# A change to a kernel

A Trainium2 kernel in Tile. Each change is traced through the code before it is run; then its result is given, and at the end why.

## The inputs

From the reference program:

~~~python
D_MODEL = 1024
BATCH = 1
SEQ = 256
DEPTH = 2
CHUNK = 64
Q_BLOCK = 128
SSD_HEADS = 8
SSD_HEAD_DIM = 64
SSD_WIDTH = SSD_HEADS * SSD_HEAD_DIM
SSD_GROUPS = 2
SSD_STATE = 128
SSD_CONV = 4
SSD_CHUNK = CHUNK
DIFF_HEADS = 4
DIFF_HEAD_DIM = 64
DIFF_V_DIM = 2 * DIFF_HEAD_DIM
DIFF_WIDTH = DIFF_HEADS * DIFF_V_DIM
ROT_DIM = DIFF_HEAD_DIM // 4
ROPE_THETA = 500000.0
MIX_WIDTH = SSD_WIDTH + DIFF_WIDTH
CONV_CH = SSD_WIDTH + 2 * SSD_GROUPS * SSD_STATE
QK_WIDTH = DIFF_HEADS * 2 * DIFF_HEAD_DIM
IN_SPLITS = (SSD_WIDTH, SSD_WIDTH + CONV_CH, SSD_WIDTH + CONV_CH + SSD_HEADS,
             SSD_WIDTH + CONV_CH + SSD_HEADS + QK_WIDTH,
             SSD_WIDTH + CONV_CH + SSD_HEADS + 2 * QK_WIDTH)
IN_COLS = SSD_WIDTH + CONV_CH + SSD_HEADS + 2 * QK_WIDTH + DIFF_WIDTH
D_FF = 2816
FFN_RES_WEIGHT = 0.5
DEEPNORM_ALPHA = (2 * DEPTH) ** 0.25
DEEPNORM_BETA = (8 * DEPTH) ** -0.25
N_SUB = 3
LN_EPS = 1e-5
~~~

The reference program's inputs, by name, type and shape:

~~~text
x: float32 [1, 256, 1024]
c: float32 [1, 1024]
positions: int32 [1, 256]
w_ada: float32 [2, 1024, 9216]
b_ada: float32 [2, 9216]
w_ffn_in: float32 [2, 2, 1024, 5632]
w_ffn_out: float32 [2, 2, 2816, 1024]
w_in: float32 [2, 1024, 3080]
conv_w: float32 [2, 4, 1024]
conv_b: float32 [2, 1024]
dt_bias: float32 [2, 8]
a_log: float32 [2, 8]
d_skip: float32 [2, 8]
ssd_norm_w: float32 [2, 512]
diff_lambda: float32 [2, 4, 64]
subln_w: float32 [2, 128]
w_out: float32 [2, 1024, 1024]
ln_g: float32 [2, 3, 1024]
ln_b: float32 [2, 3, 1024]
~~~

## The kernel

This version passes the check below. Parts that the changes do not touch are left out, as marked.

~~~python
import math
from contextlib import ExitStack
import numpy as np
import concourse.bass as bass
import concourse.tile as tile
from concourse import mybir
from concourse.masks import make_identity
# ... lines 8 to 13 stand in the diff
AX = mybir.AxisListType
PSUM = bass.MemoryType.PSUM
P = 128
D = 1024
KT = D // P
SEQ = 256
T = SEQ // P
DEPTH = 2
DFF = 2816
BC = 256
NB = DFF // BC
N_SUB = 3
ALPHA = (2 * DEPTH) ** 0.25
EPS = 1e-5
HEADS = 8
HD = 64
CHUNK = 64
# ... lines 31 to 39 stand in the diff
    ctx: ExitStack,
    tc: tile.TileContext,
    x_in: bass.AP,
    c_in: bass.AP,
    positions: bass.AP,
    w_ada: bass.AP,
    b_ada: bass.AP,
# ... lines 47 to 61 left out
):
    nc = tc.nc
    V, S, G, PE = nc.vector, nc.scalar, nc.gpsimd, nc.tensor
    cp = ctx.enter_context(tc.tile_pool(name="cp", bufs=1))
    wp = ctx.enter_context(tc.tile_pool(name="wp", bufs=NW))
    rp = ctx.enter_context(tc.tile_pool(name="rp", bufs=NRAW))
    hp = ctx.enter_context(tc.tile_pool(name="hp", bufs=NDEF + LAG))
    tp = ctx.enter_context(tc.tile_pool(name="tp", bufs=2))
    sm = ctx.enter_context(tc.tile_pool(name="sm", bufs=3))
# ... lines 71 to 73 left out
    def wtile(shape, name, dt=F32):
        return wp.tile([P] + list(shape), dt, tag="w", name=name)
    def mps(name):
        return pms.tile([P, 512], F32, tag="ms", name=name)
# ... lines 78 to 80 left out
        return pacc.tile([P, D], F32, tag="acc", name=name)
    def f(ap):
        return ap.bitcast(F32)
    def mm3(o, lh, ll, rh, rl, first, last):
        PE.matmul(o, lhsT=lh, rhs=rh, start=first, stop=False)
        PE.matmul(o, lhsT=lh, rhs=rl, start=False, stop=False)
        PE.matmul(o, lhsT=ll, rhs=rh, start=False, stop=last)
    def split(src, hi, lo):
        S.copy(hi, src)
        V.tensor_tensor(lo, src, f(hi), op=ALU.subtract)
    ident = cp.tile([P, P], F32, name="ident")
    make_identity(nc, ident)
    ones = cp.tile([P, P], F32, name="ones")
    G.memset(ones, 1.0)
    tri = cp.tile([P, P], F32, name="tri")
    G.affine_select(out=tri, in_=ones, compare_op=ALU.is_ge, fill=0.0, base=0,
                    pattern=[[1, P]], channel_multiplier=-1)
    gtm = cp.tile([P, P], F32, name="gtm")
    G.affine_select(out=gtm, in_=ones, compare_op=ALU.is_gt, fill=0.0, base=0,
                    pattern=[[-1, P]], channel_multiplier=1)
    neghalf = cp.tile([P, 16], F32, name="neghalf")
    G.memset(neghalf, -0.5)
    xs = cp.tile([P, T, D], F32, name="xs")
    uH = cp.tile([P, T, KT, P], F32R, name="uH")
    uL = cp.tile([P, T, KT, P], F32R, name="uL")
    def rstd(ms, n, name):
        r = sm.tile([P, 16], F32, tag="rs", name=name)
        G.tensor_tensor(r[:, :n], ms, neghalf[:, :n], op=ALU.pow)
        return r
    items = []
    pos = {"load": 0, "hi": 0, "lo": 0}
    raws, tiles, done = {}, {}, {}
    late = []
    def plan(kind, key, src):
# ... lines 115 to 155 stand in the diff
            k = pos["lo"]
            if k >= 2 * len(items):
# ... lines 158 to 175 stand in the diff
        upto(kind, key)
        return tiles.pop((kind, key))
    def flush():
# ... lines 179 to 184 stand in the diff
        nc.sync.dma_start(crow, c_in.rearrange("o (k p) -> (o k) p", p=P))
        brs = []
        for l in range(DEPTH):
# ... lines 188 to 199 stand in the diff
            bt = cp.tile([P, 72], F32, name=f"bcol{l}")
            V.tensor_copy(bt, pb[:, :72])
            bcol.append(bt)
    mods, gates, adas = {}, {}, {}
    def plan_ada(l, ch, q, pe=False):
        plan("adp" if pe else "ada", (l, ch, q), w_ada[l, q * 256:(q + 1) * 256, ch * D:(ch + 1) * D])
    def plan_mod(l, s):
        return [(l, 3 * s + w, q) for w in range(2) for q in range(4)]
    def plan_gate(l, s):
        return [(l, 3 * s + 2, q) for q in range(4)]
    def ada_step(key, raw, k):
        l, ch, q = key
        kt = 2 * q + k
        s, w = divmod(ch, 3)
        if kt == 0:
            adas[l, ch] = wtile([D], f"ada{l}_{ch}")
            if w == 2:
                G.memset(adas[l, ch], 0.0)
# ... lines 218 to 226 stand in the diff
    def adp_step(key, raw, k):
        l, ch, q = key
        kt = 2 * q + k
        s, w = divmod(ch, 3)
        if kt == 0:
            if (l, s) == (0, 0):
                adp[l, ch] = gps(f"adp{l}_{ch}")
            elif adp["free"] is None:
                two = aps(f"adp{l}_{ch}")
# ... lines 236 to 246 stand in the diff
    def adp_post(l, s, w, pa):
        ch = 3 * s + w
        cpy = wtile([512], f"adc{l}_{ch}")
        S.copy(cpy, pa)
        if w == 2:
            adp["free"] = None
            gr = wtile([D], f"gate{l}_{s}")
# ... lines 254 to 270 stand in the diff
        if w == 0:
            mods[l, s] = sm.tile([P, 2, KT], F32, tag="mod", name=f"mod{l}_{s}", bufs=3)
        md = mods[l, s]
        bc = bcol[l][:, ch * KT:(ch + 1) * KT]
        if w == 0:
            V.tensor_tensor(md[:, 0, :], pp[:, :KT], bc, op=ALU.add)
        else:
            V.scalar_tensor_tensor(md[:, 1, :], pp[:, :KT], 1.0, bc, op0=ALU.add, op1=ALU.add)
    def ada_post(l, s, w, acc):
        ch = 3 * s + w
        if w == 2:
            gr = wtile([D], f"gate{l}_{s}")
            gates[l, s] = gr
            half = 1.0 if s == 1 else 0.5
            for h in range(2):
                pp = mps(f"pg{l}_{s}_{h}")
# ... lines 287 to 350 stand in the diff
        lb = wtile([D], f"lb{l}_{s}")
        nc.sync.dma_start(lb, ln_b[l, s].partition_broadcast(P))
        slb = sm.tile([P, 1], F32, tag="slb", name=f"slb{l}_{s}", bufs=2)
        S.activation(lb, lb, AF.Identity, accum_out=slb)
        return lg, lb, slb
    def next_sub(l, s):
        if s < N_SUB - 1:
            return l, s + 1
        return (l + 1, 0) if l < DEPTH - 1 else None
# ... lines 360 to 394 stand in the diff
            for fn in table.get(i, ()):
                fn()
        return gap
    H1 = lambda: hi(1)
    H2 = lambda: hi(2)
    ST = lambda: step(1)
    def form_a(o, t, w):
        for kt in range(KT):
            wh, wl = w[kt // 4]
            mm3(o, uH[:, t, kt, :], uL[:, t, kt, :], wh[:, kt % 4, :], wl[:, kt % 4, :], kt == 0, kt == KT - 1)
    def form_b(o, w, j):
        sl = slice(j * P, (j + 1) * P)
        for kt in range(KT):
            wh, wl = w[kt // 4]
            mm3(o, wh[:, kt % 4, sl], wl[:, kt % 4, sl], uH[:, :, kt, :], uL[:, :, kt, :], kt == 0, kt == KT - 1)
    class Ffn:
# ... lines 411 to 444 left out
        def htile(self, b):
            self.hts[b] = (hp.tile([P, 2, SEQ], F32R, tag="hH", name=f"hH{self.nm}_{b}"),
                           hp.tile([P, 2, SEQ], F32R, tag="hL", name=f"hL{self.nm}_{b}"))
        def evac(self, o, name):
            sg = tp.tile([P, BC], F32, tag="sg", name="sg" + name)
# ... lines 450 to 462 left out
        def turn_a(self, t, b):
# ... lines 464 to 467 left out
            pt = mps(f"ph{self.nm}_{t}{b}")
# ... lines 469 to 477 left out
        def out_mm(self, t, b, j, halves=(0, 1)):
# ... lines 479 to 482 left out
            hH, hL = self.hts[b]
# ... lines 484 to 493 left out
        def rest(self, nxt):
            w0 = self.mark[NA]
# ... lines 496 to 511 left out
            upto("rows", f"o{self.nm}_{0}")
# ... lines 513 to 515 left out
            rows = None
            for b in range(NA, NB):
                step(self.mark[b] - pos["lo"])
                w = self.weights(b)
# ... lines 520 to 526 stand in the diff
                    step((target - pos["lo"] + 1 - j) // (2 - j))
                    o = gps(f"ob{self.nm}_{b}{j}")
                    form_b(o[:, 0:BC], w[0], j)
                    form_b(o[:, BC:2 * BC], w[1], j)
                    self.out_both(b - 1, j)
                    hf = self.evac(o, f"b{self.nm}_{b}{j}")
                    hH, hL = self.hts[b]
                    split(hf, hH[:, j, :], hL[:, j, :])
                    flush()
# ... lines 536 to 538 left out
            for h in range(2):
                for b in range(NB - NDEF, NB):
                    for j in range(2):
                        self.out_mm(1, b, j, (h,))
            if nxt is None:
                for t in range(T):
                    finish(self.l, self.s, t, self.accs[t], rows, gaps({}))
                return
# ... lines 547 to 552 stand in the diff
    nega = cp.tile([P, DEPTH * HEADS], F32, name="nega")
    dtb = cp.tile([P, DEPTH * HEADS], F32, name="dtb")
    dsk = cp.tile([P, DEPTH * HEADS], F32, name="dsk")
    def setup_mixer():
        inv = np.float32(ROPE_THETA) ** (-np.arange(8, dtype=np.float32) * np.float32(2.0) / np.float32(16))
        posi = sm.tile([P, T], I32, tag="posi", name="posi", bufs=1)
        for t in range(T):
            nc.sync.dma_start(posi[:, t:t + 1], positions[0:1, t * P:(t + 1) * P].rearrange("o p -> p o"))
        posf = sm.tile([P, T], F32, tag="posf", name="posf", bufs=1)
        V.tensor_copy(posf, posi)
        ang = sm.tile([P, T, 8], F32, tag="ang", name="ang", bufs=1)
# ... lines 564 to 566 left out
        kk = sm.tile([P, T, 8], F32, tag="kk", name="kk", bufs=1)
        V.tensor_scalar(kk, ang, inv2pi, None, op0=ALU.mult)
        V.tensor_scalar(kk, kk, MAGIC, None, op0=ALU.add)
        V.tensor_scalar(kk, kk, MAGIC, None, op0=ALU.subtract)
        c1 = 6.28125
        c2 = float(np.float32(np.float32((2 * math.pi - c1) * 2 ** 20).astype(np.int32)) / 2 ** 20)
        c3 = 2 * math.pi - c1 - c2
# ... lines 574 to 578 left out
        S.activation(sh, ang, AF.Sin, scale=0.5)
        V.tensor_tensor(sh, sh, sh, op=ALU.mult)
# ... lines 581 to 584 left out
        lt = wtile([DEPTH * 2, 2, 64], "dl")
# ... lines 586 to 589 left out
        V.tensor_scalar(dsk, dsk, 0.5, None, op0=ALU.mult)
# ... lines 591 to 594 left out
        for l in range(DEPTH):
            li = 0.8 - 0.6 * math.exp(-0.3 * l)
            V.tensor_tensor(lam_t[:, l:l + 1], le[:, 2 * l + 1:2 * l + 2], le[:, 2 * l:2 * l + 1], op=ALU.subtract)
            V.tensor_scalar(lam_t[:, l:l + 1], lam_t[:, l:l + 1], li, None, op0=ALU.subtract)
    class Mixer:
        def __init__(self, l, ada):
            self.l, self.ada = l, ada
            self.win, self.wo2d = w_in[l], w_out[l]
            self.nm = f"x{l}"
            self.w, self.o = {}, {}
            self.qk = None
        def plan_cols(self, key, c0):
            plan("cols", key + self.nm, self.win[:, c0:c0 + BC])
        def plan(self):
# ... lines 609 to 625 stand in the diff
            o = gps(f"oqk{self.nm}_{t}{i}")
            for j in range(2):
                k = 2 * i + j
                if k not in self.w:
                    self.w[k] = take("cols", f"qk{k}{self.nm}")
                form_a(o[:, j * BC:(j + 1) * BC], t, self.w[k])
            self.o[i, t] = o
        def evac(self, i, t):
            S.copy(self.qk[i][:, t, :], self.o.pop((i, t)))
        def start(self):
            self.qk = [wtile([T, 512], f"qk{self.nm}_{i}") for i in range(2)]
            for i in range(2):
                self.proj(i, 0)
        def gap1(self):
            return {1: [H1], 2: [lambda: self.evac(0, 0)], 3: [ST], 4: [ST]}
        def rest(self, nxt):
            mixer(self, nxt)
    def mixer(mx_, nxt):
        l, qk, nm = mx_.l, mx_.qk, mx_.nm
# ... lines 645 to 670 left out
        def turn_qk(i, t):
            pt = mps(f"pqk{nm}_{i}{t}")
# ... lines 673 to 685 left out
        def xbc_evac(b):
            o = xo.pop(b)
            for j in range(2):
                ct = 2 * b + j
                oj = o[:, j * BC:(j + 1) * BC]
                ca = tp.tile([P, SEQ], F32, tag="sg", name=f"ca{nm}_{ct}")
                S.activation(ca, oj, AF.Identity, scale=cv[:, 3, ct:ct + 1], bias=cv[:, 4, ct:ct + 1])
                for sft in range(1, 4):
                    V.scalar_tensor_tensor(ca[:, sft:], oj[:, :SEQ - sft], cv[:, 3 - sft, ct:ct + 1], ca[:, sft:],
                                           op0=ALU.mult, op1=ALU.add)
                th = tp.tile([P, SEQ], F32, tag="hf", name=f"th{nm}_{ct}")
# ... lines 697 to 704 stand in the diff
        dth = sm.tile(bcs, F32, tag="dth", name="dth" + nm, bufs=1)
        def hb(row):
            return row[:, l * HEADS:(l + 1) * HEADS].unsqueeze(1).broadcast_to(bcs)
# ... lines 708 to 718 stand in the diff
            V.scalar_tensor_tensor(da, dx, -1.0, dx, op0=ALU.mult, op1=ALU.max)
            de = sx("de")
            S.activation(de, da, AF.Exp, scale=-1.0)
            return dx, de
        def dt_finish(dx, de):
            dd = sx("dd")
            V.tensor_scalar(dd, de, 2.0, None, op0=ALU.add)
# ... lines 726 to 735 left out
            V.scalar_tensor_tensor(dt, dd, 2.0, dx, op0=ALU.mult, op1=ALU.add)
            V.tensor_tensor(aa, dt, hb(nega), op=ALU.mult)
            V.tensor_scalar(dth, dt, 0.5, None, op0=ALU.mult)
        zv = {}
        def tok_mm(n, t):
            if n not in mx_.w:
                mx_.w[n] = [take("cols", f"{n}{i}{nm}") for i in range(2)]
            o = gps(f"o{n}{nm}_{t}")
            for i in range(2):
                form_a(o[:, i * BC:(i + 1) * BC], t, mx_.w[n][i])
            if t == T - 1:
# ... lines 747 to 756 stand in the diff
            if t == 0:
                sc = aps(f"sc{nm}_0").rearrange("p (j h k) -> p j h k", j=2, h=4)
                scv = [sc[:, 0], sc[:, 1]]
            else:
                scv = [aps(f"sc{nm}_1{j}").rearrange("p (h k) -> p h k", h=4) for j in range(2)]
            at[t] = scv
            for j in range(2):
                for h in range(4):
                    PE.matmul(scv[j][:, h, :], lhsT=qT[64 * j:64 * j + 64, h, t * P:(t + 1) * P],
                              rhs=kT[64 * j:64 * j + 64, h, 0:nk], start=True, stop=True)
        def softmax(t):
            nk = (t + 1) * P
            scv = at[t]
            pr = [wtile([4, nk], f"pr{nm}_{t}{j}") for j in range(2)]
            mx = sm.tile([P, 8], F32, tag="mx", name=f"mx{nm}_{t}", bufs=2)
            ssum = sm.tile([P, 8], F32, tag="ss", name=f"ss{nm}_{t}", bufs=2)
            for j in range(2):
                V.memset(scv[j][0:CHUNK, :, nk - CHUNK:nk], -1e30)
                V.tensor_reduce(mx[:, 4 * j:4 * j + 4], scv[j], axis=AX.X, op=ALU.max)
                V.tensor_scalar(mx[:, 4 * j:4 * j + 4], mx[:, 4 * j:4 * j + 4], -0.125, None, op0=ALU.mult)
                for h in range(4):
                    S.activation(pr[j][:, h, :], scv[j][:, h, :], AF.Exp, bias=mx[:, 4 * j + h:4 * j + h + 1],
                                 scale=0.125, accum_out=ssum[:, 4 * j + h:4 * j + h + 1])
            at[t] = pr, ssum
        def combine(t):
            pr, ssum = at[t]
            V.reciprocal(ssum, ssum)
            V.tensor_scalar(ssum[:, 4:8], ssum[:, 4:8], lam_t[:, l:l + 1], None, op0=ALU.mult)
            for h in range(4):
                V.tensor_scalar(pr[1][:, h, :], pr[1][:, h, :], ssum[:, 4 + h:5 + h], None, op0=ALU.mult)
                V.scalar_tensor_tensor(pr[0][:, h, :], pr[0][:, h, :], ssum[:, h:h + 1], pr[1][:, h, :],
                                       op0=ALU.mult, op1=ALU.add)
            at[t] = pr[0]
        def turn_a(t):
            aT = wtile([T, 4, P], f"aT{nm}_{t}")
            for kt in range(t + 1):
                pt = mps(f"paT{nm}_{t}{kt}")
                for h in range(4):
                    PE.transpose(pt[:, h * P:(h + 1) * P], at[t][:, h, kt * P:(kt + 1) * P], ident)
                S.copy(aT[:, kt], pt.rearrange("p (h k) -> p h k", h=4))
            at[t] = aT
        def av(t, vt):
            aT = at.pop(t)
# ... lines 800 to 808 stand in the diff
            V.tensor_scalar(so, so, 1.0 / P, EPS, op0=ALU.mult, op1=ALU.add)
            r = rstd(so, 4, f"ro{nm}_{t}")
            y = yc(t, 1)
            for h in range(4):
                V.scalar_tensor_tensor(y[:, h * P:(h + 1) * P], po[:, h * P:(h + 1) * P], r[:, h:h + 1], sbw,
                                       op0=ALU.mult, op1=ALU.mult)
        gm = None
        ecs = sm.tile([P, 16], F32, tag="ecs", name="ecs" + nm, bufs=1)
        def h3(ap):
            return ap.rearrange("p (h d) -> p h d", h=HEADS)
# ... lines 819 to 837 left out
        xk = wtile([T, 512], "xk" + nm)
        def turn_x(t):
            pt = mps(f"pxs{nm}_{t}")
# ... lines 841 to 850 left out
        def seg(t):
            am = ssd[t]
            mt = wtile([HEADS, P], f"mt{nm}_{t}")
            for g in range(2):
                ps = mps(f"pse{nm}_{t}{g}")
                for h in range(4):
                    PE.matmul(ps[:, h * P:(h + 1) * P], lhsT=am[:, 4 * g + h, :], rhs=tri, start=True, stop=True)
                S.activation(mt[:, 4 * g:4 * g + 4, :], ps.rearrange("p (h k) -> p h k", h=4), AF.Exp)
            ssd[t] = mt
        def seg_mul(t):
            mt = ssd[t]
            for g in range(2):
# ... lines 863 to 875 stand in the diff
        def y_mm(t):
            mt = ssd.pop(t)
            pd = mps(f"pd{nm}_{t}")
# ... lines 879 to 891 stand in the diff
            sy = sm.tile([P, 2], F32, tag="sy", name=f"sy{nm}_{t}")
            for g in range(2):
                gs = slice(g * 256, (g + 1) * 256)
                S.activation(zt[:, gs], yv[:, gs], AF.Square, accum_out=sy[:, g:g + 1])
            V.tensor_scalar(sy, sy, 0.25 / 256.0, EPS, op0=ALU.mult, op1=ALU.add)
            r = rstd(sy, 2, f"ry{nm}_{t}")
            y = yc(t, 0)
            for g in range(2):
                gs = slice(g * 256, (g + 1) * 256)
                V.scalar_tensor_tensor(y[:, gs], yv[:, gs], r[:, g:g + 1], snw[:, gs], op0=ALU.mult, op1=ALU.mult)
        def to_feature(t, half):
            y = yc(t, half)
            pt = mps(f"py{nm}_{t}{half}")
            for k in range(4):
                PE.transpose(pt[:, k * P:(k + 1) * P], y[:, k * P:(k + 1) * P], ident)
            split(pt.rearrange("p (k c) -> p k c", k=4), uH[:, t, 4 * half:4 * half + 4, :],
                  uL[:, t, 4 * half:4 * half + 4, :])
        wo = {}
        accs = {}
        def proj(t, half):
            if t not in accs:
                accs[t] = aps(f"acc{nm}_{t}")
            for k in range(4 * half, 4 * half + 4):
                if k // 2 not in wo:
                    wo[k // 2] = take("rows", f"w{k // 2}{nm}")
                wh, wl = wo[k // 2][k % 2]
                for h in range(2):
                    cs = slice(h * 512, (h + 1) * 512)
                    mm3(accs[t][:, cs], uH[:, t, k, :], uL[:, t, k, :], wh[:, cs], wl[:, cs],
                        half == 1 and k == 4, half == 0 and k == 3)
        def cols(n):
            upto("cols", n + nm)
        mx_.proj(0, 1)
        pcv = mps("pcv" + nm)
        PE.transpose(pcv[:, :40], cvr, ident[:40, :40])
        V.tensor_copy(cv.rearrange("p a b -> p (a b)"), pcv[:, :40])
        V.tensor_scalar(snw, snw, 0.5, None, op0=ALU.mult)
        V.tensor_scalar(sbw, sbw, 1.0 - lam_init, None, op0=ALU.mult)
        split(wdt, wdh, wdl)
# ... lines 931 to 944 stand in the diff
        xbc_mm(2)
# ... lines 946 to 1010 stand in the diff
    subs = []
# ... lines 1012 to 1019 stand in the diff
    for sub in subs:
        sub.plan()
        sub.plan_rest()
    setup_cond()
    pts = [first_stats(t) for t in range(T)]
    step(n0)
    flush()
    setup_mixer()
    hi(2)
    modulate(0, 0, 0, pts[0], gaps({}))
    subs[0].start()
# ... lines 1031 to 1036 left out
def kernel(**inputs):
# ... lines 1038 to 1044 left out
    for name in _INS:
        a = _np.ascontiguousarray(inputs[name])
        arrays[f"in_{name}_dram"] = a
        args.append(nc.dram_tensor(f"in_{name}_dram", a.shape, _mybir.dt.from_np(a.dtype), kind="ExternalInput").ap())
    for i, (shape, dtype) in enumerate(_OUTS):
        dt = _mybir.dt.from_np(_np.dtype(dtype))
        args.append(nc.dram_tensor(f"out_{i}_dram", shape, dt, kind="ExternalOutput").ap())
# ... lines 1052 to 1056 left out
~~~

## The check

Each version is built for the chip and then run in the instruction-level simulator with its race detector on. The run must end, and the outputs must be finite and agree with the reference within bounds. A version can fail by a data race, a semaphore race, a deadlock, NaN or inf, wrong values, a read of memory that it has not written, or a refusal by the build. The simulator fills memory that was never written with NaN and refuses most reads of bytes that still belong to an earlier tile. Tile gives a tile its slot at its first write; tiles of one tag take their slots in the order in which the code first writes them, while other ready work may be reordered; a deadlock over slots is found when the kernel is built.

## Change 1, to the kernel above

~~~diff
--- before.py
+++ after.py
@@ -8,6 +8,7 @@
 from concourse._compat import with_exitstack
 F32 = mybir.dt.float32
 F32R = mybir.dt.float32r
+BF16 = mybir.dt.bfloat16
 I32 = mybir.dt.int32
 AF = mybir.ActivationFunctionType
 ALU = mybir.AluOpType
@@ -31,9 +32,12 @@
 ROPE_THETA = 500000.0
 Z0, X0, DT0, Q0, K0, V0 = 0, 512, 1536, 1544, 2056, 2568
 NA = 2
-NDEF = 3
-NW = 26
-NRAW = 4
+NDEF = 4
+NW = 27
+NRAW = 8
+AHEAD = 8
+DIRECT = False
+PRE = 4
 LAG = 1
 @with_exitstack
 def kernel_body(
@@ -115,41 +119,41 @@
         done[kind, key] = 2 * len(items) + 2
         items.append((kind, key, src))
     def issue_loads(upto):
-        while pos["load"] < min(upto, len(items)):
-            kind, key, src = items[pos["load"]]
-            shape = [P, KT, BC] if kind == "cols" else [P, 2, D]
-            raw = rp.tile(shape, F32, tag="raw", name=f"raw_{key}")
-            nc.sync.dma_start(raw, src.rearrange("(k p) c -> p k c", p=P))
-            raws[pos["load"]] = raw
+        while pos["load"] < min(upto, 2 * len(items)):
+            n = pos["load"]
+            i, h = divmod(n, 2)
+            kind, key, src = items[i]
+            half = src.rearrange("(h k p) c -> h p k c", h=2, p=P)[h]
+            raw = rp.tile([P, 4, BC] if kind == "cols" else [P, 1, D], F32, tag="raw", name=f"raw_{key}_{h}")
+            nc.sync.dma_start(raw, half)
+            raws[n] = raw if kind == "cols" else raw[:, 0, :]
             pos["load"] += 1
+    sel4 = cp.tile([P, 4], F32, name="sel4")
+    G.affine_select(out=sel4, in_=ones[:, 0:4], compare_op=ALU.is_equal, fill=0.0, base=0,
+                    pattern=[[-32, 4]], channel_multiplier=1)
+    sel2 = cp.tile([P, 2], F32, name="sel2")
+    G.tensor_tensor(sel2, sel4[:, 0:2], sel4[:, 2:4], op=ALU.add)
     sel = []
     for h in range(2):
         sl = cp.tile([P, P], F32, name=f"sel{h}")
-        G.memset(sl, 0.0)
-        G.memset(sl[32 * h:32 * h + 2, :], 1.0)
-        G.memset(sl[64 + 32 * h:65 + 32 * h, :], 1.0)
+        V.tensor_scalar(sl, ones, sel2[:, h:h + 1], None, op0=ALU.mult)
         sel.append(sl)
-    def raw_half(n):
-        i, h = divmod(n, 2)
-        kind = items[i][0]
-        return raws[i][:, 4 * h:4 * h + 4, :] if kind == "cols" else raws[i][:, h, :]
     def hi_step():
         n = pos["hi"]
         i, h = divmod(n, 2)
         kind, key, _ = items[i]
         if kind in ("ada", "adp"):
             return False
-        issue_loads(i + 1)
-        shape = [4, BC] if kind == "cols" else [D]
-        hi = wtile(shape, f"h{key}_{h}", F32R)
-        lo = wtile(shape, f"l{key}_{h}", F32R)
-        tiles.setdefault((kind, key), []).append((hi, lo))
-        S.copy(hi, raw_half(n))
+        issue_loads(n + 1)
+        ht = wtile([4, BC] if kind == "cols" else [D], f"h{key}_{h}", F32R)
+        lt = wtile([4, BC] if kind == "cols" else [D], f"l{key}_{h}", F32R)
+        tiles.setdefault((kind, key), []).append((ht, lt))
+        keep(S.copy(ht, raws[n]), "a")
         pos["hi"] += 1
         return True
     def hi(n):
         for _ in range(n):
-            if pos["hi"] >= 2 * len(items) or pos["hi"] >= 2 * pos["load"] or not hi_step():
+            if pos["hi"] >= 2 * len(items) or pos["hi"] >= pos["load"] or not hi_step():
                 return
     def step(n=1):
         for _ in range(n):
@@ -158,18 +162,27 @@
                 return
             i, h = divmod(k, 2)
             kind, key, _ = items[i]
-            issue_loads(i + 1)
+            issue_loads(k + 1)
             if kind in ("ada", "adp"):
                 pos["hi"] = max(pos["hi"], k + 1)
-                (ada_step if kind == "ada" else adp_step)(key, raw_half(k), h)
+                (ada_step if kind == "ada" else adp_step)(key, raws.pop(k), h)
             else:
                 if pos["hi"] <= k:
                     hi_step()
                 ht, lt = tiles[kind, key][h]
-                V.tensor_tensor(lt, raw_half(k), f(ht), op=ALU.subtract)
+                keep(V.tensor_tensor(lt, raws.pop(k), f(ht), op=ALU.subtract), "v")
             pos["lo"] += 1
-            if h == 1:
-                issue_loads(i + 1 + NRAW)
+            issue_loads(k + 1 + AHEAD)
+    behind = {}
+    def mark(v=None, a=None):
+        if v is not None:
+            behind["v"] = v.ins.name
+        if a is not None:
+            behind["a"] = a.ins.name
+    def keep(ins, e):
+        if e in behind:
+            tc.add_manual_dep(ins.ins, behind[e], mybir.DependencyInfo(
+                mybir.DependencyClass.NoSync, mybir.DependencyReason.DATA), reason="order of issue")
     def upto(kind, key):
         step(done[kind, key] - pos["lo"])
     def take(kind, key):
@@ -179,6 +192,7 @@
         while late:
             late.pop(0)()
     cT = cp.tile([P, KT], F32, name="cT")
+    cw = cp.tile([P, KT, 32], F32, name="cw")
     bcol = []
     def setup_cond():
         crow = tp.tile([KT, P], F32, tag="row8", name="crow", bufs=1)
@@ -188,12 +202,13 @@
             br = tp.tile([72, P], F32, tag=f"brow{l}", name=f"br{l}", bufs=1)
             brs.append(br)
             nc.sync.dma_start(br, b_ada[l].rearrange("(r p) -> r p", p=P))
-        for t in range(T):
-            nc.sync.dma_start(xs[:, t, :], x_in[0, t * P:(t + 1) * P, :])
-        issue_loads(NRAW)
+        nc.sync.dma_start(xs[:, 0, :], x_in[0, 0:P, :])
+        issue_loads(AHEAD)
+        nc.sync.dma_start(xs[:, 1, :], x_in[0, P:2 * P, :])
         pc = mps("pc")
         PE.transpose(pc[:, :KT], crow, ident[:KT, :KT])
         S.activation(cT, pc[:, :KT], AF.Silu)
+        V.tensor_copy(cw, cT.unsqueeze(2).broadcast_to([P, KT, 32]))
         for l in range(DEPTH):
             pb = mps(f"pb{l}")
             PE.transpose(pb[:, :72], brs[l], ident[:72, :72])
@@ -218,9 +233,9 @@
                 nc.sync.dma_start(adas[l, ch][0:1, :], b_ada[l, ch * D:(ch + 1) * D].unsqueeze(0))
         acc = adas[l, ch]
         if kt == 0 and w < 2:
-            V.tensor_scalar(acc, raw, cT[:, 0:1], None, op0=ALU.mult)
+            keep(V.tensor_scalar(acc, raw, cT[:, 0:1], None, op0=ALU.mult), "v")
         else:
-            V.scalar_tensor_tensor(acc, raw, cT[:, kt:kt + 1], acc, op0=ALU.mult, op1=ALU.add)
+            keep(V.scalar_tensor_tensor(acc, raw, cT[:, kt:kt + 1], acc, op0=ALU.mult, op1=ALU.add), "v")
         if kt == KT - 1:
             late.append(lambda: ada_post(l, s, w, adas.pop((l, ch))))
     adp = {"free": None}
@@ -236,11 +251,16 @@
                 adp[l, ch], adp["free"] = two[:, 0:512], two[:, 512:1024]
             else:
                 adp[l, ch], adp["free"] = adp["free"], None
-            V.memset(adp[l, ch], 0.0)
+            if w == 2:
+                gb = hp.tile([33, 512], F32, tag="hL", name=f"gb{l}_{ch}")
+                adp["bias"] = gb
+                for h in range(2):
+                    c0 = ch * D + h * 512
+                    nc.sync.dma_start(gb[32 * h:32 * h + 1, :], b_ada[l, c0:c0 + 512].unsqueeze(0))
         pa = adp[l, ch]
         for h in range(2):
             j = 32 * (2 * k + h)
-            PE.matmul(pa[j:j + 1, :], lhsT=cT[:, kt:kt + 1], rhs=raw[:, h * 512:(h + 1) * 512],
+            PE.matmul(pa[j:j + 32, :], lhsT=cw[:, kt, :], rhs=raw[:, h * 512:(h + 1) * 512],
                       start=(q == 0), stop=(q == 3), tile_position=(0, j))
         if kt == KT - 1:
             late.append(lambda: adp_post(l, s, w, adp.pop((l, ch))))
@@ -254,17 +274,15 @@
             gates[l, s] = gr
             half = 1.0 if s == 1 else 0.5
             for h in range(2):
-                c0 = ch * D + h * 512
-                nc.sync.dma_start(cpy[32 * h + 1:32 * h + 2, :], b_ada[l, c0:c0 + 512].unsqueeze(0))
-            for h in range(2):
                 pp = mps(f"pg{l}_{s}_{h}")
-                PE.matmul(pp, lhsT=sel[h], rhs=cpy, start=True, stop=True)
+                PE.matmul(pp, lhsT=sel[h], rhs=cpy, start=True, stop=False)
+                PE.matmul(pp, lhsT=ones[32 * h:32 * h + 1, :], rhs=adp["bias"][32 * h:32 * h + 1, :],
+                          start=False, stop=True)
                 V.tensor_scalar(gr[:, h * 512:(h + 1) * 512], pp, 1.0, half, op0=ALU.add, op1=ALU.mult)
             return
         pp = mps(f"pm{l}_{ch}")
-        for k in range(KT):
-            PE.matmul(pp[:, k:k + 1], lhsT=cpy[:, (k % 4) * P:(k % 4 + 1) * P], rhs=sel[k // 4][:, 0:1],
-                      start=True, stop=True)
+        for k in range(4):
+            PE.matmul(pp[:, k:8:4], lhsT=cpy[:, k * P:(k + 1) * P], rhs=sel2, start=True, stop=True)
         mod_cols(l, s, w, pp)
     def mod_cols(l, s, w, pp):
         ch = 3 * s + w
@@ -287,64 +305,80 @@
                 PE.matmul(pp, lhsT=ones, rhs=acc[:, h * 512:(h + 1) * 512], start=True, stop=True)
                 V.tensor_scalar(gr[:, h * 512:(h + 1) * 512], pp, 1.0, half, op0=ALU.add, op1=ALU.mult)
             return
+        pr = mps(f"pr{l}_{ch}")
+        for j in range(4):
+            PE.matmul(pr[32 * j:32 * j + 32, 0:256], lhsT=ones[:, 0:32], rhs=acc[:, j * 256:(j + 1) * 256],
+                      start=True, stop=True, tile_position=(0, 32 * j))
+        cpy = wtile([256], f"adc{l}_{ch}")
+        S.copy(cpy, pr[:, 0:256])
         pp = mps(f"pm{l}_{ch}")
-        for k in range(KT):
-            PE.matmul(pp[:, k:k + 1], lhsT=acc[:, k * P:(k + 1) * P], rhs=ones[:, 0:1], start=True, stop=True)
+        for k in range(2):
+            PE.matmul(pp[:, k:8:2], lhsT=cpy[:, k * P:(k + 1) * P], rhs=sel4, start=True, stop=True)
         mod_cols(l, s, w, pp)
     HALF = (slice(0, 512), slice(512, 1024))
-    def add2(a2, name):
-        nm_ = sm.tile([P, 1], F32, tag="nm", name="nm" + name)
-        V.tensor_scalar(nm_, a2[:, 0:1], a2[:, 1:2], -1.0 / D, op0=ALU.add, op1=ALU.mult)
-        return nm_
-    def sum_sq(src, nmean, junk, name):
+    junk = cp.tile([P, 512], BF16, name="junk")
+    def neg_mean(total, name, other=None):
+        m = sm.tile([P, 2], F32, tag="nm", name="nm" + name)
+        if other is None:
+            V.tensor_scalar(m[:, 0:1], total, -1.0 / (32 * D), None, op0=ALU.mult)
+        else:
+            V.tensor_scalar(m[:, 0:1], total, other, -1.0 / (32 * D), op0=ALU.add, op1=ALU.mult)
+        V.tensor_scalar(m[:, 1:2], m[:, 0:1], 32.0, None, op0=ALU.mult)
+        return m
+    def sum_sq(src, m, name):
         ss = sm.tile([P, 2], F32, tag="css", name="ss" + name)
         for h in range(2):
-            S.activation(junk[:, HALF[h]], src[:, HALF[h]], AF.Square, bias=nmean, accum_out=ss[:, h:h + 1])
+            mark(a=S.activation(junk, src[:, HALF[h]], AF.Square, bias=m[:, 0:1], scale=1.0 / 32,
+                                accum_out=ss[:, h:h + 1]))
         return ss
     def rstd_of(ss, name):
-        ve = sm.tile([P, 2], F32, tag="ve", name="ve" + name)
-        V.tensor_scalar(ve[:, 0:1], ss[:, 0:1], ss[:, 1:2], 1.0 / D, op0=ALU.add, op1=ALU.mult)
-        V.tensor_scalar(ve[:, 1:2], ve[:, 0:1], EPS, None, op0=ALU.add)
-        return rstd(ve[:, 1:2], 1, "r" + name)
-    def standardise(l, s, t, nmean, ss, gap, turn):
+        ve = sm.tile([P, 1], F32, tag="ve", name="ve" + name)
+        V.tensor_scalar(ve, ss[:, 0:1], ss[:, 1:2], EPS, op0=ALU.add, op1=ALU.add)
+        return rstd(ve, 1, "r" + name)
+    def standardise(l, s, t, m, ss, gap, turn):
         nm = f"m{l}_{s}_{t}"
         r = rstd_of(ss, nm)
         gap(3)
-        xn = wtile([D], "xn" + nm)
         pts = []
         for h in range(2):
-            V.tensor_scalar(xn[:, HALF[h]], xs[:, t, HALF[h]], nmean[:, 0:1], r[:, 0:1], op0=ALU.add, op1=ALU.mult)
+            xn = tp.tile([P, 512], F32, tag="u", name=f"xn{nm}_{h}")
+            mark(V.tensor_scalar(xn, xs[:, t, HALF[h]], m[:, 1:2], r[:, 0:1], op0=ALU.add, op1=ALU.mult))
             pt = turn(h)
             pts.append(pt)
             for k in range(4):
-                kk = 4 * h + k
-                PE.transpose(pt[:, k * P:(k + 1) * P], xn[:, kk * P:(kk + 1) * P], ident)
-        gap(4)
+                PE.transpose(pt[:, k * P:(k + 1) * P], xn[:, k * P:(k + 1) * P], ident)
         return pts
     def modulate(l, s, t, pts, gap):
         md = mods[l, s]
         nm = f"m{l}_{s}_{t}"
+        gap(4)
         for h in range(2):
             u = tp.tile([P, 4, P], F32, tag="u", name=f"u{nm}_{h}")
+            uh, ul = uH[:, t, 4 * h:4 * h + 4, :], uL[:, t, 4 * h:4 * h + 4, :]
             for k in range(4):
                 kk = 4 * h + k
                 src = pts[h][:, k * P:(k + 1) * P]
-                if k < 2:
-                    S.activation(u[:, k, :], src, AF.Identity, bias=md[:, 0, kk:kk + 1], scale=md[:, 1, kk:kk + 1])
-                else:
+                if DIRECT or k < 2:
+                    i = S.activation(uh[:, k, :] if DIRECT else u[:, k, :], src, AF.Identity,
+                                     bias=md[:, 0, kk:kk + 1], scale=md[:, 1, kk:kk + 1])
+                    if DIRECT:
+                        mark(a=i)
+                if DIRECT or k >= 2:
                     V.tensor_scalar(u[:, k, :], src, md[:, 1, kk:kk + 1], md[:, 0, kk:kk + 1],
                                     op0=ALU.mult, op1=ALU.add)
-            split(u, uH[:, t, 4 * h:4 * h + 4, :], uL[:, t, 4 * h:4 * h + 4, :])
+            if not DIRECT:
+                mark(a=S.copy(uh, u))
+            mark(V.tensor_tensor(ul, u, f(uh), op=ALU.subtract))
             gap(5 + h)
     def first_stats(t):
         nm = f"i{t}"
         s1 = sm.tile([P, 2], F32, tag="s1", name="s1" + nm)
         for h in range(2):
             V.tensor_reduce(s1[:, h:h + 1], xs[:, t, HALF[h]], axis=AX.X, op=ALU.add)
-        nmean = add2(s1, nm)
+        m = neg_mean(s1[:, 0:1], nm, s1[:, 1:2])
         two = aps("pt" + nm)
-        ss = sum_sq(xs[:, t, :], nmean, two, nm)
-        return standardise(0, 0, t, nmean, ss, gaps({}), lambda h: two[:, HALF[h]])
+        ss = sum_sq(xs[:, t, :], m, nm)
+        return standardise(0, 0, t, m, ss, gaps({}), lambda h: two[:, HALF[h]])
     def ln_rows(l, s):
         lg = wtile([D], f"lg{l}_{s}")
         nc.sync.dma_start(lg, ln_g[l, s].partition_broadcast(P))
@@ -360,35 +394,34 @@
     def finish(l, s, t, acc, rows, gap):
         lg, lb, slb = rows
         nm = f"p{l}_{s}_{t}"
-        fg = wtile([D], "fg" + nm)
+        x = xs[:, t, :]
         gap(0)
         s1 = sm.tile([P, 2], F32, tag="s1", name="s1" + nm)
         for h in range(2):
             hs = HALF[h]
-            V.tensor_tensor(fg[:, hs], acc[:, hs], gates[l, s][:, hs], op=ALU.mult)
-            V.scalar_tensor_tensor(fg[:, hs], xs[:, t, hs], ALPHA, fg[:, hs], op0=ALU.mult, op1=ALU.add,
-                                   accum_out=s1[:, h:h + 1])
-        nmean = add2(s1, nm)
-        ss = sum_sq(fg, nmean, acc, nm)
+            V.tensor_tensor(acc[:, hs], acc[:, hs], gates[l, s][:, hs], op=ALU.mult)
+            mark(V.scalar_tensor_tensor(x[:, hs], x[:, hs], ALPHA, acc[:, hs], op0=ALU.mult, op1=ALU.add,
+                                        accum_out=s1[:, h:h + 1]))
+        m = neg_mean(s1[:, 0:1], nm, s1[:, 1:2])
+        ss = sum_sq(x, m, nm)
         sq = sm.tile([P, 1], F32, tag="sq1", name="sq" + nm)
-        V.scalar_tensor_tensor(fg, fg, nmean[:, 0:1], lg, op0=ALU.add, op1=ALU.mult, accum_out=sq)
+        mark(V.scalar_tensor_tensor(acc, x, m[:, 1:2], lg, op0=ALU.add, op1=ALU.mult, accum_out=sq))
         r = rstd_of(ss, nm)
         gap(1)
         nx = next_sub(l, s)
         if nx is None:
             for hs in HALF:
-                V.scalar_tensor_tensor(xs[:, t, hs], fg[:, hs], r[:, 0:1], lb[:, hs], op0=ALU.mult, op1=ALU.add)
-                nc.sync.dma_start(out[0, t * P:(t + 1) * P, hs], xs[:, t, hs])
+                V.scalar_tensor_tensor(x[:, hs], acc[:, hs], r[:, 0:1], lb[:, hs], op0=ALU.mult, op1=ALU.add)
+                nc.sync.dma_start(out[0, t * P:(t + 1) * P, hs], x[:, hs])
             return
-        n2 = sm.tile([P, 2], F32, tag="n2", name="n2" + nm)
-        V.tensor_scalar(n2[:, 0:1], sq, r[:, 0:1], slb[:, 0:1], op0=ALU.mult, op1=ALU.add)
-        V.tensor_scalar(n2[:, 1:2], n2[:, 0:1], -1.0 / D, None, op0=ALU.mult)
+        n2 = sm.tile([P, 1], F32, tag="n2", name="n2" + nm)
+        V.tensor_scalar(n2, sq, r[:, 0:1], slb[:, 0:1], op0=ALU.mult, op1=ALU.add)
+        m = neg_mean(n2, "q" + nm)
         for hs in HALF:
-            V.scalar_tensor_tensor(xs[:, t, hs], fg[:, hs], r[:, 0:1], lb[:, hs], op0=ALU.mult, op1=ALU.add)
-        nmean = n2[:, 1:2]
-        ss = sum_sq(xs[:, t, :], nmean, acc, "q" + nm)
+            mark(V.scalar_tensor_tensor(x[:, hs], acc[:, hs], r[:, 0:1], lb[:, hs], op0=ALU.mult, op1=ALU.add))
+        ss = sum_sq(x, m, "q" + nm)
         gap(2)
-        pts = standardise(nx[0], nx[1], t, nmean, ss, gap, lambda h: mps(f"pt{nm}_{h}"))
+        pts = standardise(nx[0], nx[1], t, m, ss, gap, lambda h: mps(f"pt{nm}_{h}"))
         modulate(nx[0], nx[1], t, pts, gap)
     def gaps(table):
         def gap(i):
@@ -520,7 +553,7 @@
                 self.htile(b)
                 if b == NB - 1:
                     rows = ln_rows(self.l, self.s)
-                    target = done["rows", f"o{self.nm}_{b}"] + (4 if nxt else 0)
+                    target = done["rows", f"o{self.nm}_{b}"] + (PRE if nxt else 0)
                 else:
                     target = self.mark[b + 1]
                 for j in range(2):
@@ -547,6 +580,8 @@
             finish(self.l, self.s, 0, self.accs[0], rows, gaps({0: [H2], 1: [H1], 2: [ST], 3: [ST], 4: [ST], 5: [ST]}))
             nxt.start()
             finish(self.l, self.s, 1, self.accs[1], rows, gaps(nxt.gap1()))
+    fold = cp.tile([16, HEADS], F32, name="fold")
+    V.tensor_tensor(fold, ident[0:16, 0:8], ident[0:16, 8:16], op=ALU.add)
     inv2pi = 1.0 / (2.0 * math.pi)
     cs_t = cp.tile([P, T, 2, 8], F32, name="cs_t")
     lam_t = cp.tile([P, DEPTH], F32, name="lam_t")
@@ -609,17 +644,13 @@
             for i, c0 in enumerate((Q0, Q0 + BC, K0, K0 + BC)):
                 self.plan_cols(f"qk{i}", c0)
         def plan_rest(self):
-            early, ada = self.ada
-            for n, b in enumerate((2, 3, 0, 1)):
+            for b in (2, 3, 0, 1):
                 self.plan_cols(f"c{b}", X0 + b * BC)
-                for a in early[2 * n:2 * n + 2]:
-                    plan_ada(*a, pe=True)
-            for i in range(2):
-                self.plan_cols(f"v{i}", V0 + i * BC)
-            for a in ada:
+            for n in "vz":
+                for i in range(2):
+                    self.plan_cols(f"{n}{i}", (V0 if n == "v" else Z0) + i * BC)
+            for a in self.ada:
                 plan_ada(*a, pe=True)
-            for i in range(2):
-                self.plan_cols(f"z{i}", Z0 + i * BC)
             for q in (2, 3, 0, 1):
                 plan("rows", f"w{q}{self.nm}", self.wo2d[q * 256:(q + 1) * 256, :])
         def proj(self, i, t):
@@ -697,8 +728,8 @@
                 S.activation(th, ca, AF.Tanh, scale=0.5)
                 dst = (xcx if ct < 4 else xcb)[:, ct % 4, :]
                 V.scalar_tensor_tensor(dst, th, 1.0, ca, op0=ALU.add, op1=ALU.mult)
-        wdh = sm.tile([P, KT, HEADS], F32R, tag="wdh", name="wdh" + nm, bufs=1)
-        wdl = sm.tile([P, KT, HEADS], F32R, tag="wdl", name="wdl" + nm, bufs=1)
+        wdc = sm.tile([P, KT, 2 * HEADS], F32R, tag="wdc", name="wdc" + nm, bufs=1)
+        wdh, wdl = wdc[:, :, 0:HEADS], wdc[:, :, HEADS:2 * HEADS]
         bcs = [P, T, HEADS]
         dt = sm.tile(bcs, F32, tag="dt", name="dt" + nm, bufs=1)
         aa = sm.tile(bcs, F32, tag="aa", name="aa" + nm, bufs=1)
@@ -708,11 +739,15 @@
         def sx(name):
             return sm.tile(bcs, F32, tag="sx", name=name + nm, bufs=6)
         def dt_mm():
+            pf_ = mps("pdf" + nm)
+            for kt in range(KT):
+                PE.matmul(pf_[0:16, 0:SEQ], lhsT=wdc[:, kt, :], rhs=uH[:, :, kt, :], start=(kt == 0), stop=False)
+                PE.matmul(pf_[0:8, 0:SEQ], lhsT=wdh[:, kt, :], rhs=uL[:, :, kt, :], start=False, stop=(kt == KT - 1))
+            df = tp.tile([16, SEQ], F32, tag="sg", name="df" + nm)
+            S.copy(df, pf_[0:16, 0:SEQ])
             pdt = mps("pdt" + nm)
             for t in range(T):
-                for kt in range(KT):
-                    mm3(pdt[:, t * 8:(t + 1) * 8], uH[:, t, kt, :], uL[:, t, kt, :], wdh[:, kt, :], wdl[:, kt, :],
-                        kt == 0, kt == KT - 1)
+                PE.matmul(pdt[:, t * 8:(t + 1) * 8], lhsT=df[:, t * P:(t + 1) * P], rhs=fold, start=True, stop=True)
             dx = sx("dx")
             V.tensor_tensor(dx, pdt[:, :16].rearrange("p (t h) -> p t h", t=T), hb(dtb), op=ALU.add)
             da = sx("da")
@@ -747,10 +782,14 @@
                 del mx_.w[n]
             zv[n, t] = o
         ycat = {}
+        def kept(i, name):
+            return hp.tile([P, 512], F32, tag="hL" if i else "hH", name=name + nm)
+        def brief(name):
+            return tp.tile([P, 512], F32, tag="u", name=name + nm)
         def yc(t, half):
-            if t not in ycat:
-                ycat[t] = wtile([2, 512], f"yc{nm}_{t}")
-            return ycat[t][:, half, :]
+            if (t, half) not in ycat:
+                ycat[t, half] = kept(half, f"yc{t}{half}")
+            return ycat[t, half]
         at = {}
         def scores_mm(t):
             nk = (t + 1) * P
@@ -800,9 +839,9 @@
             po = mps(f"po{nm}_{t}")
             for h in range(4):
                 for kt in range(t + 1):
-                    PE.matmul(po[:, h * P:(h + 1) * P], lhsT=aT[:, kt, h, :], rhs=vt[:, kt, h * P:(h + 1) * P],
+                    PE.matmul(po[:, h * P:(h + 1) * P], lhsT=aT[:, kt, h, :], rhs=vt[kt][:, h * P:(h + 1) * P],
                               start=(kt == 0), stop=(kt == t))
-            sq = wtile([512], f"sqo{nm}_{t}")
+            sq = brief(f"sqo{t}")
             so = sm.tile([P, 4], F32, tag="so", name=f"so{nm}_{t}")
             for h in range(4):
                 S.activation(sq[:, h * P:(h + 1) * P], po[:, h * P:(h + 1) * P], AF.Square, accum_out=so[:, h:h + 1])
@@ -863,13 +902,13 @@
                 mg = mt[:, 4 * g:4 * g + 4, :]
                 V.tensor_tensor(mg, mg, gm[:, g, t, :].unsqueeze(1).broadcast_to([P, 4, P]), op=ALU.mult)
         def carry():
-            xe = wtile([512], "xe" + nm)
+            xe = brief("xe")
             V.tensor_tensor(h3(xe), h3(xd[:, 0, :]), hbc(ecs[:, 0:8]), op=ALU.mult)
             pf = mps("pf" + nm)
             for g in range(2):
                 PE.matmul(pf[:, g * 256:(g + 1) * 256], lhsT=gm[:, g, 2, :], rhs=xe[:, g * 256:(g + 1) * 256],
                           start=True, stop=True)
-            yo = wtile([512], "yo" + nm)
+            yo = brief("yo")
             V.tensor_tensor(h3(yo), h3(pf), hbc(ecs[:, 8:16]), op=ALU.mult)
             V.tensor_tensor(xk[:, 1, :], xk[:, 1, :], yo, op=ALU.add)
         yvt = []
@@ -879,13 +918,12 @@
             for h in range(HEADS):
                 PE.matmul(pd[:, h * HD:(h + 1) * HD], lhsT=mt[:, h, :], rhs=xd[:, t, h * HD:(h + 1) * HD],
                           start=True, stop=True)
-            if not yvt:
-                yvt.append(wtile([T, 512], "yv" + nm))
-            V.tensor_tensor(yvt[0][:, t, :], pd, xk[:, t, :], op=ALU.add)
+            yvt.append(kept(t, f"yv{t}"))
+            V.tensor_tensor(yvt[t], pd, xk[:, t, :], op=ALU.add)
         def gate_z(t):
             o = zv.pop(("z", t))
-            yv = yvt[0][:, t, :]
-            zt = wtile([512], f"zt{nm}_{t}")
+            yv = yvt[t]
+            zt = brief(f"zt{t}")
             S.activation(zt, o, AF.Tanh, scale=0.5)
             V.scalar_tensor_tensor(zt, zt, 1.0, o, op0=ALU.add, op1=ALU.mult)
             V.tensor_tensor(yv, yv, zt, op=ALU.mult)
@@ -931,14 +969,14 @@
         rope(0, 0)
         mx_.evac(1, 0)
         turn_qk(0, 0)
-        cols("c2")
+        step(2)
         rope(1, 0)
         mx_.proj(1, 1)
         mx_.w = {}
         turn_qk(1, 0)
         mx_.evac(0, 1)
         rope(0, 1)
-        cols("c3")
+        step(2)
         dtp = dt_mm()
         mx_.evac(1, 1)
         rope(1, 1)
@@ -946,65 +984,68 @@
         turn_qk(0, 1)
         turn_qk(1, 1)
         dt_finish(*dtp)
-        cols("c0")
+        step(2)
         xbc_evac(2)
         scores_mm(0)
         xbc_mm(3)
         softmax(0)
-        cols("c1")
+        step(2)
         xbc_evac(3)
+        scores_mm(1)
         xbc_mm(0)
         cums()
-        cols("v0")
-        flush()
+        softmax(1)
+        step(2)
         xbc_evac(0)
-        scores_mm(1)
         gm = gram()
         xbc_mm(1)
-        softmax(1)
         seg_pre(0)
         combine(0)
-        cols("v1")
+        step(2)
         xbc_evac(1)
         turn_a(0)
         seg(0)
         tok_mm("v", 0)
-        vt = wtile([T, 512], "vt" + nm)
+        vt = [kept(t, f"vt{t}") for t in range(T)]
         seg_pre(1)
         seg_mul(0)
+        step(2)
         combine(1)
-        S.copy(vt[:, 0, :], zv.pop(("v", 0)))
+        S.copy(vt[0], zv.pop(("v", 0)))
         turn_x(0)
+        step(2)
         turn_x(1)
         seg(1)
         y_mm(0)
         tok_mm("v", 1)
-        cols("z0")
         seg_mul(1)
+        cols("z1")
         turn_a(1)
-        S.copy(vt[:, 1, :], zv.pop(("v", 1)))
+        S.copy(vt[1], zv.pop(("v", 1)))
         av(0, vt)
+        tok_mm("z", 0)
         carry()
-        cols("z1")
         y_mm(1)
-        tok_mm("z", 0)
+        upto("rows", f"w2{nm}")
         flush()
         av(1, vt)
         gate_z(0)
         to_feature(0, 1)
-        upto("rows", f"w2{nm}")
+        upto("rows", f"w3{nm}")
         tok_mm("z", 1)
+        to_feature(0, 0)
+        upto("rows", f"w0{nm}")
+        proj(0, 1)
+        upto("rows", f"w1{nm}")
+        proj(0, 0)
+        rows = ln_rows(l, s)
+        gate_z(1)
         to_feature(1, 1)
-        upto("rows", f"w3{nm}")
-        gate_z(1)
-        proj(0, 1)
-        to_feature(0, 0)
-        rows = ln_rows(l, s)
-        proj(0, 0)
         to_feature(1, 0)
         proj(1, 1)
         proj(1, 0)
         step(4)
+        flush()
         finish(l, s, 0, accs[0], rows, gaps({0: [H2], 1: [H1], 2: [ST], 3: [ST], 4: [ST], 5: [ST]}))
         nxt.start()
         finish(l, s, 1, accs[1], rows, gaps(nxt.gap1()))
@@ -1012,8 +1053,9 @@
     for l in range(DEPTH):
         m = [plan_mod(l, s) for s in range(N_SUB)]
         g = [plan_gate(l, s) for s in range(N_SUB)]
-        after = plan_mod(l + 1, 0) if l + 1 < DEPTH else []
-        subs += [Ffn(l, 0, m[1] + g[0]), Mixer(l, (m[2], g[1])), Ffn(l, 2, g[2] + after)]
+        last = l + 1 == DEPTH
+        subs += [Ffn(l, 0, m[1] + (g[0] + m[2] if l == 0 else m[2])), Mixer(l, g[1]),
+                 Ffn(l, 2, g[2] + ([] if last else plan_mod(l + 1, 0) + plan_gate(l + 1, 0)))]
     for a in plan_mod(0, 0):
         plan_ada(*a, pe=True)
     n0 = 2 * len(items)
~~~

### Trace

1. Hunks in order.
- Constants: BF16 added, NDEF 3→4, NW 26→27, NRAW 4→8, plus AHEAD 8 and PRE 4.
- Loader: tag `raw` now holds one half-item (4 KiB); `raws` is indexed by half. New `sel4`, `sel2`; `sel` rebuilt.
- `keep`/`mark`: NoSync edges.
- `cw`, the order of the `xs` loads, and `adp` matmuls on 32 rows; the bias moves to `gb` (tag `hL`).
- `ada_post` and `adp_post` reductions; layer-norm statistics scaled by 1/32, with bf16 `junk`.
- `xn` in tag `u`; `finish` works in `xs` and PSUM.
- `fold`, and `dt_mm` transposed.
- Mixer tiles move to `hH`, `hL` and `u`; the mixer is reordered; the ada lists are redistributed.

2. Loader. `"(h k p) c -> h p k c"` gives 1024 = 2·4·128 rows for cols and 256 = 2·1·128 for the others, matching `[P,4,BC]` and `[P,1,D]`. Halves 0..7 load in setup. After step k, `issue_loads(k + 1 + AHEAD)` loads half k+8, for which one of the tag's slots, such as k's, must be free. Could k still be needed? `raws.pop(k)` is the last read, and `hi` for k came before it. The last trips stop at `2 * len(items)`. `hi` cannot outrun `pos["load"]`. Closed.

3. The target is always earlier in the code, so the edges make no cycle. `behind` exists before any call, and `if e in behind` skips a key that is not marked yet.

4. `adp` without its memset. Does S.copy(cpy, pa) read unwritten PSUM? j = 32·(2k+h) takes 0, 32 at kt=0 and 64, 96 at kt=1, both with q=0 and start=True. Each write covers 32 partitions × 512 columns. By the Trainium skill's PSUM page a start clears bits per bank and written quadrant, so the strips do not clear one another. All 128 rows are written. `cw` is written in `setup_cond`, before the first `step(n0)`. Closed.

5. Selectors. p − 32i = 0 keeps a one at p=32i in `sel4`. `sel2` column h has ones at 32h and 64+32h, the strips k=0 and k=1 of half h. For k=1, `pp[:, 1:8:4]` takes columns 1 and 5, which are chunks 1 and 4+1. For `ada_post`, strip j holds columns 256j..256j+255, and `pp[:, k:8:2]` receives chunk 2j+k. k=0 gives 0,2,4,6 and k=1 gives 1,3,5,7. Every start there is a single non-accumulating matmul, so clearing bits loses no data.

6. Gate bias. `gb` rows 0 and 32 are written by DMA, and only those rows are read, with `ones[32 * h:32 * h + 1, :]` on the same start partition. Could the K=1 matmul at row 32 collide with the full one in that bank? The PSUM page speaks of different row tiles of one tiling mode; here the first matmul occupies the whole array, including the row strip that the second uses. The page gives no measurement for this mix. No fault is shown, but some doubt stays.

7. Statistics. Square(x/32 − mean/32) summed over 1024 columns equals the variance, since 32² = 1024. `m[:, 1:2]` is −mean. Adding the two sums and EPS gives the right operand for the power. `junk` is bf16, but `accum_out` is fp32 `ss`, and nothing reads `junk`. Is accumulation low precision? The accumulator output is not bf16.

8. `finish`. Each VectorE instruction has one PSUM tensor (`acc`) and SBUF for the rest. `x` becomes alpha·x + acc·gate; `acc` becomes (x−mean)·lg; `x` becomes acc·r + lb. `sum_sq(x)` reads before the overwrite, and Tile tracks that. The next mean uses sq·r + slb over D. Same algebra as before.

9. `dt_mm`. Rows 0..7 hold wh·uH and rows 8..15 wl·uH; then wh·uL adds onto rows 0..7. Only kt=0 starts. The 8-row write finds bits set, so it accumulates; it leaves rows 8..15 alone. Those rows never receive stop=True, which by the skill's PSUM page has no observable effect on hardware. `fold[i,h]` is one at i=h and i=h+8, so the second matmul transposes and sums. `pf_[0:16]` is fully written before the copy.

10. Tag `hL` has NDEF+LAG = 5 slots. A mixer writes gb, vt1, yc01, yv1, yc11: five at most. `hH` gets vt0, yv0, yc00, yc10: four. The FFN holds at most four blocks, the deferred ones, and its tiles are last read before the mixer writes. `u` has two slots: xe and yo together, else one sqo or zt. No later-code release is needed.

11. Step counts. PRE 4 and four ST in `finish` cover qk0..qk3 (8 halves); gap1 adds c2 (10). Eight `step(2)` reach c3, c0, c1, v0, v1, z0, z1 and the gate's first two halves (26). Each use comes no earlier, and `take` calls `upto`. So `adp` takes its acc tile after softmax(1) has read the scores, and `flush()` after w2 releases it before `proj`.

12. Tag `w`, 27 slots. At `nxt.start`: 16 for qk weights, 2 qk, gate, lg, lb make 21; c2 makes 25. At z1: 16 weights, two pr, aT, mt, am, and the SSD tiles come to about 26. Some allocations are left out, so this is close but no excess is shown. `xn`, `fg`, `yc`, `vt` and `yv` have left the tag.

13. Order of the mixer tail. `tok_mm("z", 1)` reads uH[:,1] before `to_feature(1, *)`; `gate_z(1)` precedes `to_feature(1, 0)`; w2, w3, w0, w1 match the plan, and half 1 still starts the accumulation. `mod` has 3 buffers: (0,0), (0,1), (0,2), then (1,0) reuses the first, already read. The FFN's spreading of 20 ada items is left out.

14. Space. Growth is wp 4, hp 4, cw 1, junk 1 KiB and small tiles, about 10 KiB; raw stays 32 KiB. The total cannot be formed from the printed lines.

15. No certain fault emerged. The riskiest new access is the full read of `pa` without a memset, closed by `pa[j:j + 32, :]` with start at q=0. Remaining risks are a slot deadlock in `w` or a space refusal. The forecast is a pass.

Verdict before the run: it passes the check (chance of passing: 73 in 100).

### Result

The version passed the check.

## Why change 1 passed

A near version read memory that it had not written, or went out of bounds:

~~~text
RuntimeError: Attempt to read data for psum tensor adp0_0_204 (id: 6) accessed memory that's partially uninitialized
~~~

From that version to this one:

~~~diff
--- before.py
+++ after.py
@@ -261,5 +261,5 @@
         for h in range(2):
             j = 32 * (2 * k + h)
-            PE.matmul(pa[j:j + 1, :], lhsT=cT[:, kt:kt + 1], rhs=raw[:, h * 512:(h + 1) * 512],
+            PE.matmul(pa[j:j + 32, :], lhsT=cw[:, kt, :], rhs=raw[:, h * 512:(h + 1) * 512],
                       start=(q == 0), stop=(q == 3), tile_position=(0, j))
         if kt == KT - 1:
~~~

The easiest place to break is the PSUM tile behind `pa`. The change deletes `V.memset(adp[l, ch], 0.0)`, yet `S.copy(cpy, pa)` still reads all 128 partitions by 512 columns. What keeps it right is `PE.matmul(pa[j:j + 32, :], lhsT=cw[:, kt, :], ...)`. With `j = 32 * (2 * k + h)`, q=0 gives j = 0, 32 (k=0) and 64, 96 (k=1), four strips of 32 rows with `start=True`, so every row is overwritten. `cw` repeats each `cT` column 32 times and is filled in `setup_cond` before any such step.

The near version kept `pa[j:j + 1, :]`: four rows written, 124 not. Its run stopped on `adp0_0_204`, "partially uninitialized"; the message does not name the reader, likely `S.copy(cpy, pa)` in `adp_post`, the consumer of that tile. In the kernel before the change the same one-row matmul was protected by the memset. The deciding rule, that a read needs written bytes, comes from the check and the message; the row counts come from the code. The repeated rows do no harm, since `sel` and `sel2` are one only at one row per strip. On the chip the near version would have copied stale PSUM contents; not run.

The trace in hindsight. The forecast was right. Step 4 decided it: the strips 0, 32, 64, 96, each 32 rows and 512 columns wide, cover `pa` without the memset, and step 15 names that access as the riskiest. Step 12's "about 26" rests on left-out allocations, and step 14 forms no total; the pass settles that the build finds neither a slot deadlock nor a lack of space. Step 11's "Each use comes no earlier" and step 10's claim about the FFN tiles lean partly on left-out lines. Step 6's doubt about the one-row bias matmul is settled for the simulator only; on the chip it is not run.

To carry over. When a change drops the memset of a PSUM tile that is later copied whole, add up the rows and columns its starting matmuls write and check that they cover everything the copy reads.
